# A change to a kernel

A Trainium2 kernel in raw Bass. Each change is traced through the code before it is run; then its result is given, and at the end why.

## The inputs

From the reference program:

~~~python
D_MODEL = 1024
BATCH = 1
SEQ = 256
DEPTH = 1
CONV_A_WIDTH = 512
CONV_A_K = 3
DN_HEADS = 8
DN_DK = 128
DN_DV = 128
DN_CONV_K = 5
CHUNK = 64
DN_QK = DN_HEADS * DN_DK
DN_VW = DN_HEADS * DN_DV
N_BRANCH = 2
D_FF = 2816
N_MOD = 9
EPS = 1e-6
SPLIT_SIZES = (
    CONV_A_WIDTH,
    CONV_A_WIDTH,
    CONV_A_WIDTH,
    2 * DN_QK + DN_VW,
    DN_VW,
    4 * DN_HEADS,
    N_BRANCH * D_MODEL,
)
IN_COLS = sum(SPLIT_SIZES)
SPLIT_OFFSETS = tuple(int(v) for v in np.cumsum(SPLIT_SIZES)[:-1])
DEPTH_2 = 2
N_META = 16
RMS_EPS = 1e-6
D_FF_2 = 4 * D_MODEL
N_EVEN = (DEPTH_2 + 1) // 2
N_ODD = DEPTH_2 // 2
RWKV_HEAD = 64
RWKV_WIDTH = D_MODEL // 2
RWKV_HEADS = RWKV_WIDTH // RWKV_HEAD
DECAY_RANK = 64
ICLR_RANK = 64
GATE_RANK = 128
GN_EPS = RWKV_HEAD * 1e-5
POOL_WIDTH = D_MODEL - RWKV_WIDTH
POOL_WINDOWS = (2, 4, 8, 16)
POOL_GROUPS = len(POOL_WINDOWS)
POOL_GROUP_W = POOL_WIDTH // POOL_GROUPS
EVEN_IN = SHIFT_WIDTH + POOL_WIDTH
DIFF_HEADS = 8
SUBLN_EPS = 1e-5
def setup_inputs(seed=0):
    out = dict(first_inputs(seed))
    for name, value in second_inputs(seed + 1).items():
        if name != "x":
            out[name + "_2"] = value
    return out
def setup_inputs(seed=0):
    import zlib
    import numpy as np
    out = dict(_drawn_inputs(seed))
    spreads = {}
    factors = {'norm_ffn1': 4.367,
     'dn_norm': 35.334,
     'norm_ffn2': 29.41,
     'ev_w_up_2': 2.985,
     'ev_a0_2': 3.246,
     'ev_k_k_2': 102.653,
     'ev_ln_b_2': 3.651,
     'norm_mix': 3.01}
    for name, (base, spread) in spreads.items():
        noise = np.random.default_rng([zlib.crc32(name.encode()), seed]).standard_normal(out[name].shape)
        drawn = base * np.exp(spread * noise) if base else spread * noise
        out[name] = __import__('jax').numpy.asarray(drawn.astype(out[name].dtype))
    for name, factor in factors.items():
        out[name] = (out[name] * factor).astype(out[name].dtype)
    return out
~~~

## The kernel

This version passes the check below. Parts that the changes do not touch are left out, as marked.

~~~python
from contextlib import ExitStack
import numpy as np
import concourse.bass as bass
from concourse import mybir
F32 = mybir.dt.float32
F32R = mybir.dt.float32r
ALU = mybir.AluOpType
ACT = mybir.ActivationFunctionType
AX = mybir.AxisListType
P = 128
D = 1024
DT = D // P
T1 = 256
META = 16
T2 = T1 + META
# ... lines 16 to 19 left out
HEADS = 8
SLAB_K = 8
SLAB_N = 256
RING = 4
LANDED = 16
# ... lines 25 to 48 left out
class Section:
    def __init__(self, name, pairs, kts, pick, rs=1, taker="dve", ada0=None, flat=False):
        self.name, self.pairs, self.kts, self.pick, self.rs = name, pairs, kts, pick, rs
        self.g = len(kts)
        self.ada0, self.flat = ada0, flat
        self.taker, self.r0, self.s0, self.o0, self.t0, self.other = taker, 0, 0, 0, 0, None
class Plan:
    def __init__(self):
        self.sections = []
        self.raw = []
        self.s = self.o = 0
        self.taken = {"act": 0, "dve": 0}
    def add(self, sec, between=()):
        sec.r0, sec.s0, sec.o0 = len(self.raw), self.s, self.o
        sec.t0 = self.taken[sec.taker]
# ... lines 64 to 80 left out
def by_cols(name, kts, layer=0, c0=0):
# ... lines 82 to 103 left out
    return pick
EV_ORDER = (6, 2, 3, 0, 1, 4, 5)
# ... lines 106 to 112 stand in the diff
ADA_IN_MIX = (UPFRONT + BESIDE_UP) // 2
ADA_LATE = UPFRONT + BESIDE_UP + BESIDE_CA
# ... lines 115 to 117 left out
def make_plan():
# ... lines 119 to 123 left out
    S = {}
    def add(name, pairs, pick, kts=K8, between=(), **kw):
        S[name] = plan.add(Section(name, pairs, kts, pick, **kw), between)
# ... lines 127 to 140 left out
    late = ADA_SLABS - ADA_LATE
# ... lines 142 to 159 left out
    for r, (sec, n, g) in enumerate(plan.raw):
# ... lines 161 to 180 left out
def rope():
# ... lines 182 to 184 left out
def constants():
# ... lines 186 to 198 left out
    place, cols, at0 = {}, [], 0
# ... lines 200 to 214 left out
def build(nc, t, plan, S, const_cols, place):
    with ExitStack() as ctx:
        def sb(name, shape, dt=F32, c=ctx):
            return c.enter_context(nc.sbuf_tensor(name, shape, dt))
# ... lines 219 to 236 left out
        raw = sb("raw", [P, RING, SLAB_K, SLAB_N])
        w_at = nc.sbuf_base
        w_hi = sb("w_hi", [P, 2, SLAB_K, SLAB_N], F32R)
        w_lo = sb("w_lo", [P, 2, SLAB_K, SLAB_N], F32R)
# ... lines 241 to 243 left out
        x_hi = sb("x_hi", [P, DT, T2], F32R)
        x_lo = sb("x_lo", [P, DT, T2], F32R)
# ... lines 246 to 256 left out
        stat = sb("stat", [P, 4, T2])
        root_junk = sb("root_junk", [P, 1])
        c_act = sb("c_act", [P, DT])
        banks = [ctx.enter_context(nc.psum_tensor(f"bank{i}", [P, 512], F32)) for i in range(8)]
        def const(name, rows=P):
            a, b = place[name]
            return cst[0:rows, a:b]
# ... lines 264 to 274 left out
        raw_used = sem("raw_used")
        hi_done = sem("hi_done")
        slab_done = sem("slab_done")
        act_took = sem("act_took")
        dve_took = sem("dve_took")
# ... lines 280 to 284 left out
        def link(eng, who, ins):
            steps[who] += 1
            ins.then_inc(step[who], 1)
            eng.wait_ge(step[who], steps[who])
# ... lines 289 to 358 left out
        def act_pairs(act, sec, take, peeled=1, ahead=False, whole=True):
# ... lines 360 to 371 left out
        def dve_pairs(dve, sec, take, between=None, ahead=False, whole=True):
# ... lines 373 to 386 left out
        def keep_busy(stationary, moving, times, bank=7):
            for _ in range(times):
                nc.tensor.matmul(banks[bank][:, 0:moving.shape[-1]], stationary, moving, start=True, stop=True)
        def pe_pairs(pe, sec, xh, xl, L, after=None, norm=None, tile_ready=None, U=2, busy=0, begun=(), by_tiles=False, busy_bank=7, lead=None):
# ... lines 391 to 433 left out
        KA = SLAB // ADA_N
        def dve_ada(dve, blk, b, half, r, r_at, landed, k0=0, k1=KA, odd=stat_odd):
# ... lines 436 to 469 left out
        norm_count, mid_count, lo_count, hi_count, add_count = [0], [0], [0], [0], [0]
        n_add = sem("n_add")
        n_sq, n_sum, n_ms, n_y, n_mid, n_hi, n_lo = (sem(x) for x in ("n_sq", "n_sum", "n_ms", "n_y", "n_mid", "n_hi", "n_lo"))
        def root_tables(act):
            nc.scalar.activation(root_junk[:], col("eps_row", 0), ACT.Abs_reciprocal_sqrt)
        def inverse_root(dve, act_wait, act_done, ms, y, tmp, out, ms_wait=None, between=None):
# ... lines 476 to 483 left out
        class Norm:
            def __init__(self, src, L, a_cols, b_cols=None, prep=None, dst=None, add_to=None, folded=False):
# ... lines 486 to 494 left out
            def square(self, act, u, sq):
                nc.scalar.activation(sq[:, 2 * u:2 * u + 2], self.src[:, 2 * u:2 * u + 2], ACT.Square).then_inc(n_sq, 1)
# ... lines 497 to 502 left out
                        nc.tensor.matmul(banks[6][:, 0:self.L], const("ones"), sq[:, k], start=k == 0, stop=False)
                pe.wait_ge(n_sq, 4 * self.q + u + 1)
                for k in (2 * u, 2 * u + 1):
                    mm = nc.tensor.matmul(banks[6][:, 0:self.L], const("ones"), sq[:, k], start=k == 0, stop=k == DT - 1)
# ... lines 507 to 516 left out
            def root_on_act(self, act, L=None):
                self.rooted_on_act, L = True, L or self.L
                sums = banks[6][:, 0:L]
                act.wait_ge(n_sum, self.q + 1)
                nc.scalar.activation(stat[:, 1, 0:L], sums, ACT.Abs_reciprocal_sqrt, bias=col("eps_row", 0), scale=1.0 / D).then_inc(n_y, 1)
                nc.scalar.activation(stat[:, 0, 0:L], sums, ACT.Identity, bias=col("eps_row", 0), scale=1.0 / D).then_inc(n_ms, 1)
            def root_on_dve(self, dve):
                self.rooted_on_dve, L = True, self.L
                inverse_root(dve, n_y, self.q + 1, stat[:, 0, 0:L], stat[:, 1, 0:L], stat[:, 2, 0:L], stat[:, 3, 0:L], n_ms)
            def on_act(self, act, mid=None, between=None, between_at=0):
# ... lines 527 to 537 left out
            def on_dve(self, dve, mid=None):
# ... lines 539 to 558 left out
            def wait_tile(self, eng, k):
                eng.wait_ge(n_lo, self.lo0 + k + 1)
            def wait_scaled(self, eng, k):
                eng.wait_ge(n_mid, self.mid0 + k + 1)
        class LateNorm(Norm):
            def __init__(self, src, L, a_cols):
                Norm.__init__(self, src, L, a_cols)
                self.add0 = add_count[0]
                add_count[0] += 3
            def on_act(self, act, mid=None, between=None):
                for k in range(DT):
                    nc.scalar.activation(x_of(self.L)[0][:, k, 0:self.L], self.src[:, k], ACT.Identity, bias=0.0, scale=self.a_cols(k)).then_inc(n_hi, 1)
            def on_dve(self, dve, mid=None):
                for k in range(DT):
                    dve.wait_ge(n_hi, self.hi0 + k + 1)
                    nc.vector.scalar_tensor_tensor(out=x_of(self.L)[1][:, k, 0:self.L], in0=self.src[:, k], scalar=self.a_cols(k),
                                                   in1=x_of(self.L)[0][:, k, 0:self.L].bitcast(F32), op0=ALU.mult, op1=ALU.subtract).then_inc(n_lo, 1)
# ... lines 576 to 578 left out
            def add_squares(self, dve, sq, n):
                half = (4, 2, 1)[n]
                if n:
                    dve.wait_ge(n_add, self.add0 + n)
                else:
                    dve.wait_ge(n_sq, 4 * self.q + 4)
                nc.vector.tensor_tensor(sq[:, 0:half], sq[:, 0:half], sq[:, half:2 * half], ALU.add).then_inc(n_add, 1)
            def one_total(self, pe, sq):
                pe.wait_ge(n_add, self.add0 + 3)
                nc.tensor.matmul(banks[6][:, 0:self.L], const("ones"), sq[:, 0], start=True, stop=True).then_inc(n_sum, 1)
            def squared_on_dve(self, dve, rr):
# ... lines 590 to 595 stand in the diff
                    out=scale_col[:], in0=mod[:, 8 * scale:8 * scale + 8], scalar=1.0, in1=col(w_name, 0, 8), op0=ALU.add, op1=ALU.mult))
            return (lambda k: scale_col[:, k:k + 1]), (lambda k: mod[:, 8 * shift + k:8 * shift + k + 1]), prep
        h1 = h[:, :, META:T2]
        norm_ffn1 = Norm(h1, T1, *modulation("norm_ffn1", 0, 1))
# ... lines 600 to 617 left out
        def opening_dve(dve):
            dve.wait_ge(vec_in, 16)
            dve.wait_ge(c_ready, 1)
            def slab(a):
                blk, half = a // 2, a % 2
                dve_ada(dve, blk, blk % 2, half, a, a, LANDED * (a // RING + 1), odd=odd0[0][:])
# ... lines 624 to 650 left out
        class Chain:
            def __init__(self, tag):
                self.p_zero, self.p_ready, self.p_done, self.yu_ready, self.y_half, self.y_mid, self.y_done, self.whole_zero, self.whole_diag, self.whole_done = (
                    sem(f"{x}_{tag}") for x in ("p_zero", "p_ready", "p_done", "yu_ready", "y_half", "y_mid", "y_done", "whole_zero", "whole_diag", "whole_done"))
                self.grown = {"p": 0, "y": 0, "yu": 0, "mid": 0, "diag": 0, "whole": 0, "zero": 0, "clear": 0, "half": 0}
        class Inverse:
            def __init__(self, a_t, x, y, prod, whole, nh, C, flip, on, p_banks=(0, 1), y_banks=(4, 5)):
# ... lines 658 to 810 left out
            def __init__(self, parts, store):
                self.pairs = [(sec, n) for sec, pairs in parts for n in pairs]
                self.store = store
                self.done = {"pe": 0, "act": 0, "dve": 0}
                self.t0 = self.pairs[0][0].t0
            def slab(self, p):
                sec, n = self.pairs[p]
                return sec, 0, numbers(sec, None, 0, n, 0)
# ... lines 819 to 865 left out
            def on_dve(self, dve, upto):
                for m in range(self.done["dve"], upto):
                    if m % 4 == 3 and m // 4 + 2 < len(self.pairs):
                        split_lo(dve, self.slab(m // 4 + 2))
                self.done["dve"] = upto
        def swiglu(ups, down, gate, norm, then, first=False):
# ... lines 872 to 888 left out
                    def _(sp):
                        if first:
                            opening_sp(sp)
                        load_to(sp, down.r0 + 12 + RING)
# ... lines 893 to 908 left out
                        def square(i, u, U):
                            taken(act, down, None, u, 0)
                            then.square(act, u, sq)
# ... lines 912 to 1021 left out
        half_done, half_took, spilled = sem("half_done"), sem("half_took"), sem("spilled")
# ... lines 1023 to 1037 left out
            def _(sp):
                sp.dma_start(w_ba[:], t["w_ba"]).then_inc(small, 16)
                sp.dma_start(heads_row[:], t["heads"]).then_inc(small, 16)
                load_to(sp, S["qkv"].r0 + 12 + RING)
# ... lines 1042 to 1232 left out
                nc.tensor.matmul(banks[6][:, 256:288], const("ones")[0:1], heads_row[:].rearrange("p a b c -> p (a b c)"),
                                 start=True, stop=True).then_inc(ba_sem, 1)
# ... lines 1235 to 1248 left out
                                mm = nc.tensor.matmul(banks[6][:, 32 + 16 * d + 8 * c:40 + 16 * d + 8 * c], const("ones"), g_log[:, c, d], start=True, stop=True)
# ... lines 1250 to 1256 left out
                                mm = nc.tensor.matmul(banks[7][:, at0:at0 + 1], k_sq[:, m % 2, j, c * P:(c + 1) * P], const("ones")[:, 0:1], start=True, stop=True)
# ... lines 1258 to 1293 left out
            def _(sp):
                load_to(sp, S["gates1"].r0 + 1 + RING)
# ... lines 1296 to 1603 left out
            def _(sp):
                sp.wait_ge(spilled, 16 * 8)
                sp.dma_start(four(zt[:]), stored_tiles(0)).then_inc(z_in, 16)
                sp.dma_start(four(gate[:, 0:DT]), stored_tiles(4)).then_inc(gate_in, 16)
                load_to(sp, S["w_out"].r0 + 4 + RING)
            @block.scalar
            def _(act):
                def square(n):
                    if n >= 2:
                        act.wait_ge(on_sum, n - 1)
                    nc.scalar.activation(osq[:, 2 * (n % 2):2 * (n % 2) + 2], o_sum[:, 2 * n:2 * n + 2], ACT.Square)
                    nc.scalar.activation(qsq[:, 2 * (n % 2):2 * (n % 2) + 2], q_t[:, 2 * n:2 * n + 2], ACT.Square, scale=0.128).then_inc(on_sq, 1)
# ... lines 1616 to 1664 left out
                    nc.tensor.matmul(out, const("ones"), osq[:, 2 * (n % 2):2 * (n % 2) + 2], start=True, stop=False)
                    nc.tensor.matmul(out, const("ones"), qsq[:, 2 * (n % 2):2 * (n % 2) + 2], start=False, stop=True).then_inc(on_sum, 1)
# ... lines 1667 to 1739 left out
        def g_row(layer, k):
            return lambda ft: col("norm_g_2", (layer * 4 + k) * DT + ft)
        class BothNorms(Norm):
            def __init__(self, sq_both, sq_meta, n_sq2):
                Norm.__init__(self, h, T2, None, folded=True)
                add_count[0] += 2
                self.sq_both, self.sq_meta, self.n_sq2 = sq_both, sq_meta, n_sq2
# ... lines 1747 to 1757 left out
                        nc.tensor.matmul(banks[5][:, 0:META], const("ones"), self.sq_meta[:, k], start=k == 0, stop=k == DT - 1)
# ... lines 1759 to 1762 left out
                    nc.tensor.matmul(banks[6][:, 0:T1], const("ones"), sq[:, k], start=k == 0, stop=False)
                for k in (0, 1):
                    nc.tensor.matmul(banks[5][:, META:T2], const("ones"), self.sq_both[:, k], start=k == 0, stop=False)
                pe.wait_ge(n_sq, 4 * self.q + 4)
                for k in (6, 7):
                    mm = nc.tensor.matmul(banks[6][:, 0:T1], const("ones"), sq[:, k], start=False, stop=k == DT - 1)
# ... lines 1769 to 1771 left out
                    nc.tensor.matmul(banks[5][:, META:T2], const("ones"), self.sq_both[:, k], start=False, stop=k == DT - 1)
# ... lines 1773 to 1781 left out
            def on_act(self, act, mid, between):
                self.root_on_act(act, T1)
                between()
                act.wait_ge(q["ms2"], 1)
                nc.scalar.activation(stat[:, 1], stat[:, 0], ACT.Abs_reciprocal_sqrt, bias=col("eps_row", 0)).then_inc(q["y2"], 1)
                Norm.on_act(self, act, mid)
# ... lines 1788 to 1840 left out
        with nc.Block() as block:
            @block.sync
            def _(sp):
                sp.dma_start(w_up[:], t["ev_ups"][:, 0]).then_inc(q["ev_small"], 16)
                sp.dma_start(g_up[:], t["ev_ups"][:, 1]).then_inc(q["ev_small"], 16)
                load_to(sp, S["ev_u"].r0 + 2 + RING)
# ... lines 1847 to 1960 left out
            def _(pe):
# ... lines 1962 to 1979 left out
                def beside_u(i, n, U):
                    if n == 0:
                        pe.wait_ge(q["kk_ms"], 1)
                        pe.wait_ge(q["sh_done"], VAL2 + 1)
                        for c in range(3):
                            C = min(P, T2 - c * P)
# ... lines 1986 to 2037 left out
        with nc.Block() as block:
            @block.sync
            def _(sp):
                sp.dma_start(pool_wc[:], t["pool_w"]).then_inc(m["pw"], 16)
# ... lines 2042 to 2218 left out
            def _(act):
                def square(c):
                    C = min(P, T2 - c * P)
                    act.wait_ge(m["d2"], c + 1)
                    if c:
                        act.wait_ge(m["ms"], c)
                    nc.scalar.activation(dev2[0:C], dev[0:C, c], ACT.Square).then_inc(m["d2_sq"], 1)
                def root(c):
                    C = min(P, T2 - c * P)
# ... lines 2228 to 2233 left out
                def outputs(c):
                    C = min(P, T2 - c * P)
# ... lines 2236 to 2272 left out
            def _(dve):
# ... lines 2274 to 2331 left out
                def solved(c):
                    C = min(P, T2 - c * P)
                    dve.wait_ge(m["ww"], c + 1)
                    nc.vector.tensor_copy(w_r[0:C], banks[1][0:C]).then_inc(m["ww_out"], 1)
                def right_side(c):
                    C = min(P, T2 - c * P)
                    dve.wait_ge(m["rr"], c + 1)
                    nc.vector.tensor_copy(rhs_r[0:C], banks[0][0:C]).then_inc(m["rr_out"], 1)
                def centred(c):
                    C = min(P, T2 - c * P)
# ... lines 2342 to 2346 left out
                def variance(c):
                    C = min(P, T2 - c * P)
# ... lines 2349 to 2351 left out
                def normed(c):
                    C = min(P, T2 - c * P)
# ... lines 2354 to 2441 left out
        def plain(sec, xh, xl, dst, before=None, norm=None, then=None, L=T2, store=None, begun=()):
            late_then = isinstance(then, LateNorm)
            with ExitStack() as c, nc.Block() as block:
                uid[0] += 1
                tile = lambda name, n=L: sb(f"{name}{uid[0]}", [P, DT, n], c=c)
                mid = tile("mid", before.L if before else L) if before or norm else None
                sq = tile("sq") if norm else None
                @block.sync
                def _(sp):
                    load_to(sp, sec.r0 + sec.pairs * sec.g + RING)
                    if store:
                        store(sp, norm)
# ... lines 2454 to 2477 left out
                def _(dve):
                    if before:
                        before.on_dve(dve, mid)
                    dve_pairs(dve, sec, lambda i, u, U: norm.fold(dve, u, sq) if norm else None)
                    if norm:
                        norm.on_dve(dve, mid)
                @block.tensor
                def _(pe):
# ... lines 2486 to 2490 left out
                    if then and not late_then:
                        for u in range(4):
                            then.total(pe, u, sq)
        def mixer_out(sec, layer, tag, hs, L, xh=x_hi, xl=x_lo, begun=()):
            with ExitStack() as c:
                out = sb(f"mixed{tag}", [P, DT, L], c=c)
                norm, then = Norm(out, L, g_row(layer, 1), add_to=hs, folded=True), LateNorm(hs, L, g_row(layer, 2))
# ... lines 2498 to 2509 stand in the diff
                hid_lo = sb(f"mh_lo{layer}", [P, FF2T, pitch], F32R, c)[:, :, 0:L]
                relu = sb(f"relu{layer}", [P, 2, 2, L], c=c)
                sq = sb(f"relu2{layer}", [P, 2, 2, L], c=c)
                mid = over_x[:, 1, :, 0:L]
                s_sq, s_hi, s_lo = (sem(f"{x}{layer}") for x in ("mlp_sq", "mlp_hi", "mlp_lo"))
                with nc.Block() as block:
                    @block.sync
                    def _(sp):
                        load_to(sp, down.r0 + down.pairs * down.g + RING)
                        if store:
                            store(sp, norm)
                    @block.scalar
                    def _(act):
# ... lines 2523 to 2537 left out
                        act_pairs(act, up, take, ahead=True, whole=False)
                        split_hi_ahead(act, down)
                        take(None, up.pairs - 1, 1)
                        def square(i, u, U):
                            taken(act, down, None, u, 0)
# ... lines 2543 to 2549 stand in the diff
                    @block.vector
                    def _(dve):
                        dve.sem_inc(s_lo, 2)
                        before.on_dve(dve)
                        def low_part(i, u, U):
                            b, n = u % 2, at(i, U, u)
                            dve.wait_ge(s_hi, n + 1)
                            nc.vector.tensor_tensor(hid_lo[:, bass.ds(n * 2, 2)], sq[:, b], hid_hi[:, bass.ds(n * 2, 2)].bitcast(F32), ALU.subtract).then_inc(s_lo, 1)
                            if i is None and u == 14:
                                before.squared_on_dve(dve, rr[:])
                        def add_squares(i, u, U):
                            if i is None and u == 13:
                                before.add_squares(dve, squares, 0)
                            if i is None and u == 14:
                                before.add_squares(dve, squares, 1)
                                before.add_squares(dve, squares, 2)
# ... lines 2566 to 2568 left out
                        def scaled(i, u, U):
                            norm.fold(dve, u, squares)
                            outputs_ready(dve, down, None, u, 0)
                            for j in range(2):
# ... lines 2573 to 2579 stand in the diff
                            if i is None and u == 14:
                                before.one_total(pe, squares)
# ... lines 2582 to 2601 stand in the diff
        v_at = sb("v_at", [P, 3, HEADS, P], c=at_)
        by_sin = sb("by_sin", [P, 2, 2, T2], c=at_)
        turning = sb("turning", [P, P + 2 * T2], c=at_)
        rotate, cos_t, sin_t = turning[:, 0:P], turning[:, P:P + T2], turning[:, P + T2:P + 2 * T2]
        prob = sb("prob", [P, 2, 2, T2], c=at_)
# ... lines 2607 to 2612 stand in the diff
        lam_row = sb("lam_row", [1, 4, 64], c=at_)
# ... lines 2614 to 2620 stand in the diff
        names = ("sq", "sum", "ms", "y", "mid", "hi", "lo")
        b_ = {n: sem("b_" + n) for n in names}
        GROUPS, UNITS, STREAMED = 4, 2 * HEADS, 12
        units = [(head, qt) for head in range(HEADS) for qt in range(2)]
        woven = [S[f"od_{x}{g}"] for g in range(GROUPS) for x in "qkv"] + [S["od_out"]]
        slots = range(-4, UNITS + 6)
# ... lines 2627 to 2632 stand in the diff
        def score_banks(n):
            return (4, 5) if n > STREAMED and n % 2 else (2, 3)
# ... lines 2635 to 2638 left out
        def slab(p):
            return woven[p], 0, numbers(woven[p], None, 0, 0, 0)
        def target(g, kind, j):
            return q_at[:, 2 * g + j] if kind == 0 else k_at[:, 2 * g + j]
        def kept(kind):
# ... lines 2644 to 2649 left out
        with nc.Block() as block:
            @block.sync
            def _(sp):
                sp.dma_start(turning[:], t["turning"]).then_inc(a["turn"], 16)
                sp.dma_start(lam_row[:], t["od_lambda_2"]).then_inc(a["lam"], 16)
                load_to(sp, S["od_out"].r0 + 1 + RING)
            @block.tensor
            def _(pe):
                def quarter(m):
                    p, j, k0 = m // 4, m // 2 % 2, 4 * (m % 2)
                    sec, _, (r, r_at, s, s_at, _) = slab(p)
                    cols = kept(p % 3)
                    if m % 4 == 0:
                        pe.wait_ge(raw_used, r + 1 + RING)
                        if p == 0:
                            keep_busy(w_hi[:, s_at % 2, 0, 0:P], w_hi[:, s_at % 2, 1], FIRST_BUSY)
                    if k0 == 0 and p:
                        if j:
                            taken(pe, woven[p - 1], None, 0, 0)
                        else:
                            pe.wait_ge(a["half_took"], p)
# ... lines 2671 to 2677 stand in the diff
                        nc.tensor.matmul(out, hi, x_lo[:, k, cols], start=False, stop=False)
# ... lines 2679 to 2684 stand in the diff
                    if kind:
                        pe.wait_ge(a["rope"], 4 * g + 2)
                    elif g:
                        pe.wait_ge(a["v_out"], 2 * g)
                    n = T2 - kept(kind).start
                    for j in range(2):
                        pe.wait_ge(a["by_sin"], 4 * g + 2 * kind + j + 1)
                        nc.tensor.matmul(banks[4 + j][:, 0:n], rotate, by_sin[:, kind, j, 0:n], start=True, stop=True).then_inc(a["rot"], 1)
                def rows_of_values(g):
                    half_took = 3 * g + 3
# ... lines 2695 to 2706 left out
                def scores(n):
                    head, qt, C, K = dims(n)
# ... lines 2709 to 2718 left out
                def transposed_weights(n):
                    head, qt, C, K = dims(n)
# ... lines 2721 to 2727 left out
                def weighted_values(n):
                    head, qt, C, K = dims(n)
# ... lines 2730 to 2748 left out
                    nc.tensor.matmul(sum_bank(g)[:].rearrange("p (j n) -> p j n", j=2), const("ones"), asq[:], start=True, stop=True).then_inc(b_["sum"], 1)
# ... lines 2750 to 2762 left out
                for s in slots:
# ... lines 2764 to 2767 left out
                        scores(s)
                    if s in SUMMED:
# ... lines 2770 to 2775 stand in the diff
                        transposed_weights(s - 2)
# ... lines 2777 to 2787 left out
                        begin_out()
# ... lines 2789 to 2794 stand in the diff
                def turn_products(g, kind, j):
                    p = 3 * g + kind
                    half_ready(dve, p, j)
                    if g == 0 and kind == 0 and j == 0:
# ... lines 2799 to 2808 stand in the diff
                    for j in range(2):
                        dve.wait_ge(a["rot"], 4 * g + 2 * kind + j + 1)
                        if j:
                            taken(dve, woven[p], None, 0, 0)
                        else:
                            dve.wait_ge(a["half_took"], p + 1)
                        y = target(g, kind, j)
                        nc.vector.tensor_tensor(y, y, banks[4 + j][:, 0:n], ALU.add).then_inc(a["rope"], 1)
                def unit(n):
                    now, before = 0 <= n < UNITS, 0 <= n - 1 < UNITS
                    if now:
                        head, qt, C, K = dims(n)
                        b = n % 2
                        two = [banks[x] for x in score_banks(n)]
# ... lines 2823 to 2827 left out
                    if before:
                        _, _, C1, K1 = dims(n - 1)
                        b1 = (n - 1) % 2
                        m_ = smx[0:C1, b1]
                    if now:
                        dve.wait_ge(step["dve"], masked)
                        for comp in range(2):
# ... lines 2835 to 2841 stand in the diff
                        dve.wait_ge(step["dve"], inverse)
                        weight = mark("dve", nc.vector.tensor_tensor(m_[:, 8:9], m_[:, 7:8], lam[0:C1], ALU.mult))
                        if n >= 3:
                            dve.wait_ge(u_["tr"], n - 2)
                        first = mark("dve", nc.vector.tensor_scalar(attn[0:C1, b1, 0:K1], prob[0:C1, b1, 0, 0:K1], m_[:, 6:7], None, ALU.mult))
                    if before:
                        dve.wait_ge(step["dve"], max(first, weight))
                        nc.vector.scalar_tensor_tensor(out=attn[0:C1, b1, 0:K1], in0=prob[0:C1, b1, 1, 0:K1], scalar=m_[:, 8:9], in1=attn[0:C1, b1, 0:K1],
                                                       op0=ALU.mult, op1=ALU.add).then_inc(u_["attn"], 1)
# ... lines 2851 to 2853 left out
                def normed(g):
                    inverse_root(dve, b_["y"], g + 1, art[:, g % 2], art[:, 2 + g % 2], art[:, 4], art[:, 5])
                    nc.vector.scalar_tensor_tensor(out=both(o_at, g), in0=both(o_at, g), scalar=sub_w[:], in1=art[:, 5], op0=ALU.mult, op1=ALU.mult).then_inc(b_["mid"], 1)
# ... lines 2857 to 2874 stand in the diff
                        if i == 2:
# ... lines 2876 to 2880 left out
                        mean_square(SUMMED[s])
# ... lines 2882 to 2889 stand in the diff
                            turned(g, 1)
                        if i and 3 * g + i + 1 < len(woven):
                            split_lo(dve, slab(3 * g + i + 1))
                    for group in ROOTED.get(s - 1, ()):
                        normed(group)
                    for group in ROOTED.get(s - 2, ()):
                        low(group)
            @block.scalar
            def _(act):
# ... lines 2899 to 2901 left out
                def copy_values(g, j):
                    half_ready(act, 3 * g + 2, j)
                    if g:
                        act.wait_ge(a["vr"], 2 * g)
                    nc.scalar.activation(v_t2[:, j], banks[j][:, 0:T2], ACT.Copy).then_inc(act_took if j else a["half_took"], 1)
# ... lines 2907 to 2915 stand in the diff
                    act.wait_ge(u_["nmax"], n + 1)
                    if n >= 2:
# ... lines 2918 to 2924 stand in the diff
                    act.wait_ge(u_["tr"], n + 1)
                    if n >= 2:
                        act.wait_ge(u_["pv"], n - 1)
                    for kt in range(qt + 2):
                        R = min(P, K - kt * P)
                        ins = nc.scalar.activation(attn_tr[0:R, n % 2, kt, 0:C], banks[6][0:R, kt * P:kt * P + C], ACT.Copy)
                    ins.then_inc(u_["tr_out"], 1)
                def head_out(head):
# ... lines 2933 to 2936 left out
                    act.wait_ge(u_["o_out"], head + 1)
                    nc.scalar.activation(asq[:, head % 2], o_at[:, head], ACT.Square).then_inc(b_["sq"], 1)
                def root(g):
                    act.wait_ge(b_["ms"], g + 1)
                    nc.scalar.activation(art[:, 2 + g % 2], art[:, g % 2], ACT.Abs_reciprocal_sqrt).then_inc(b_["y"], 1)
# ... lines 2942 to 2950 stand in the diff
                        value_rows(s // 4)
# ... lines 2952 to 2955 left out
                    if 0 <= s - 2 < UNITS:
# ... lines 2957 to 2962 stand in the diff
                        root(group)
# ... lines 2964 to 2967 left out
                        split_next(3 * g + 2)
# ... lines 2969 to 2974 stand in the diff
                norm.wait_tile(sp, k)
                sp.dma_start(t["out"][:, k], h1[:, k]).then_inc(stored, 16)
            sp.wait_ge(stored, 16 * DT)
        mlp(S["mlp1_1"], S["mlp2_1"], 1, before_mlp, lambda: None, h1, T1, store)
# ... lines 2979 to 2987 left out
    plan, S = make_plan()
# ... lines 2989 to 3011 left out
~~~

## The check

Each version is built for the chip and then run in the instruction-level simulator with its race detector on. The run must end, and the outputs must be finite and agree with the reference within bounds. A version can fail by a data race, a semaphore race, a deadlock, NaN or inf, wrong values, a read of memory that it has not written, or a refusal by the build. The simulator fills memory that was never written with NaN and refuses most reads of bytes that still belong to an earlier tile. The race detector takes semaphore waits and drains, with what follows from them, as order. Queue order serves between TensorE's matmuls and transposes, except in the row-tile case below; on another engine it does not order a compute instruction's write after an earlier compute instruction's read, whatever the distance. It also counts as data races, when nothing orders them, two engines on one PSUM bank and 32-partition quadrant, reads included; two matmuls from different row tiles of one tiling mode into one bank and quadrant; and two Pool instructions in which different Q7 cores both read or both write the same 16 partitions, the cores being counted from each operand's start partition. A wait on an engine's compute instruction covers its earlier compute instructions. Most reads of SBUF or PSUM bytes last written under another tensor's name are refused, padding included.

## Change 1, to the kernel above

~~~diff
--- before.py
+++ after.py
@@ -106,7 +106,7 @@
 NEEDED = P
 GAP_BUSY, LATE_BUSY, FIRST_BUSY, TAIL_BUSY = 40, 32, 20, 8
 LEVEL_BUSY, STEP_BUSY, END_BUSY = 12, 8, 24
-UP_BUSY, RECURRENT_BUSY = 28, 50
+UP_BUSY, RECURRENT_BUSY, SEAM_BUSY = 28, 50, 12
 X_BEFORE = 112
 OPEN_BUSY = (2, 5, 9, 7, 3)
 ADA_SLABS, UPFRONT, BESIDE_UP, BESIDE_CA = 36, 8, FF1T, 2
@@ -590,6 +590,10 @@
                 L = self.L
                 inverse_root(dve, n_y, self.q + 1, stat[:, 0, 0:L], stat[:, 1, 0:L], stat[:, 2, 0:L], stat[:, 3, 0:L], n_ms)
                 link(dve, "dve", nc.vector.tensor_tensor(rr, stat[:, 3, 0:L], stat[:, 3, 0:L], ALU.mult))
+        class AttentionNorm(LateNorm):
+            def __init__(self, src, L, a_cols):
+                LateNorm.__init__(self, src, L, a_cols)
+                lo_count[0] -= DT
         def modulation(w_name, shift, scale):
             def prep(dve):
                 link(dve, "dve", nc.vector.scalar_tensor_tensor(
@@ -2498,12 +2502,13 @@
                 plain(sec, xh, xl, out, norm=norm, then=then, L=L, begun=begun)
             return then
         def mlp(up, down, layer, before, make_then, hs, L, store=None):
-            whole = ExitStack()
-            out = sb(f"down_out{layer}", [P, DT, L], c=whole)
+            kept, whole = ExitStack(), ExitStack()
+            out = sb(f"down_out{layer}", [P, DT, L], c=kept)
             squares = sb(f"late_sq{layer}", [P, DT, L], c=whole)
             rr = sb(f"late_rr{layer}", [P, L], c=whole)
             norm = Norm(out, L, g_row(layer, 3), add_to=hs, folded=True)
             then = make_then()
+            late = isinstance(then, AttentionNorm)
             with ExitStack() as c:
                 pitch = -(-L // 64) * 64
                 hid_hi = sb(f"mh_hi{layer}", [P, FF2T, pitch], F32R, c)[:, :, 0:L]
@@ -2543,7 +2548,7 @@
                             norm.square(act, u, squares)
                         act_pairs(act, down, square, ahead=True)
                         norm.on_act(act)
-                        if then:
+                        if then and not late:
                             for u in range(4):
                                 norm.wait_tile(act, 2 * u + 1)
                                 then.square(act, u, squares)
@@ -2573,7 +2578,10 @@
                                 ins = nc.vector.tensor_tensor(out[:, 2 * u + j], out_bank(down, u, j)[:, 0:L], rr[:], ALU.mult)
                             ins.then_inc(dve_took, 1)
                         dve_pairs(dve, down, scaled, ahead=True)
-                        norm.on_dve(dve, mid)
+                        if late:
+                            norm.root_on_dve(dve)
+                        else:
+                            norm.on_dve(dve, mid)
                     @block.tensor
                     def _(pe):
                         def one_total(i, u, U):
@@ -2582,20 +2590,24 @@
                         pe_pairs(pe, up, *x_of(L), L, one_total, norm=before)
                         pe_pairs(pe, down, hid_hi, hid_lo, L, tile_ready=lambda k: pe.wait_ge(s_lo, 2 + k // 2 + 1))
                         norm.total(pe, 3, squares)
-                        if then:
+                        if late:
+                            keep_busy(hid_hi[:, 0, 0:P], hid_hi[:, 1, 0:T1], SEAM_BUSY)
+                        elif then:
                             keep_busy(hid_hi[:, 0, 0:P], hid_hi[:, 1, 0:T1], GAP_BUSY)
                             for u in range(4):
                                 then.total(pe, u, squares)
             whole.close()
+            if late:
+                return then, norm, out, kept
+            kept.close()
             return then
         before_mlp = mixer_out(S["ev_out"], 0, "0", h, T2, begun=POOL_TILES)
-        before_attention = mlp(S["mlp1_0"], S["mlp2_0"], 0, before_mlp, lambda: Norm(h, T2, g_row(1, 0)), h, T2)
+        before_attention, mlp_norm, mlp_out, mlp_kept = mlp(S["mlp1_0"], S["mlp2_0"], 0, before_mlp, lambda: AttentionNorm(h, T2, g_row(1, 0)), h, T2)
         end_of_stage()
         LAM_INIT = float(0.8 - 0.6 * np.exp(-0.3))
         od = ExitStack()
         o_hi, o_lo = (sb(n, [P, HEADS, T1], F32R, od) for n in ("o_hi", "o_lo"))
         at_ = ExitStack()
-        mid_od = sb("mid_od", [P, DT, T2], c=at_)
         q_at, o_at = (sb(n, [P, HEADS, T1], c=at_) for n in ("q_at", "o_at"))
         k_at = sb("k_at", [P, HEADS, T2], c=at_)
         v_t2 = sb("v_t2", [P, 2, T2], c=at_)
@@ -2607,6 +2619,8 @@
         attn = sb("attn", [P, 2, T2], c=at_)
         attn_tr = sb("attn_tr", [P, 2, 3, P], c=at_)
         smx = sb("smx", [P, 2, 10], c=at_)
+        cos_k, sin_k = (sb(n, [P, T2], c=at_) for n in ("cos_k", "sin_k"))
+        root_q, root_k = (sb(n, [P, 4], c=at_) for n in ("root_q", "root_k"))
         asq = sb("asq", [P, 2, T1], c=at_)
         art = sb("art", [P, 6, 2, T1], c=at_)
         sub_w = sb("sub_w", [P, 1], c=at_)
@@ -2614,7 +2628,7 @@
         lam_p = sb("lam_p", [1, 2, 64], c=at_)
         lam_s = sb("lam_s", [1, 4], c=at_)
         lam = sb("lam", [P, 1], c=at_)
-        names = ("turn", "lam", "lam_x", "lam_e", "lam_mm", "half_done", "half_took", "by_sin", "rot", "rope", "vr", "v_out")
+        names = ("turn", "lam", "lam_x", "lam_e", "lam_mm", "half_done", "half_took", "by_sin", "rot", "rope", "vr", "v_out", "x_low", "root", "root_mm", "root_col", "turn_k")
         a = {n: sem("a_" + n) for n in names}
         names = ("sc", "mask", "max", "nmax", "exp", "p0", "attn", "tr", "tr_out", "pv", "o_out")
         u_ = {n: sem("u_" + n) for n in names}
@@ -2627,6 +2641,7 @@
         SUMMED = {8: 0, 12: 1, 16: 2, 19: 3}
         ROOTED = {8: (0,), 16: (1, 2), 19: (3,)}
         OUT_BEGUN = 6
+        ROOT_COLUMNS = [(META, P), (META + P, P), (0, P), (P, P), (2 * P, META)]
         def dims(n):
             head, qt = units[n]
             return head, qt, P, META + (qt + 1) * P
@@ -2671,7 +2686,7 @@
                     out = banks[j][:, 0:T2 - cols.start]
                     for k in range(k0, k0 + 4):
                         if p == 0 and j == 0:
-                            before_attention.wait_tile(pe, k)
+                            pe.wait_ge(a["x_low"], k + 1)
                         hi = w_hi[:, s_at % 2, k, j * P:(j + 1) * P]
                         lo = w_lo[:, s_at % 2, k, j * P:(j + 1) * P]
                         nc.tensor.matmul(out, hi, x_hi[:, k, cols], start=k == 0, stop=False)
@@ -2679,6 +2694,11 @@
                         mm = nc.tensor.matmul(out, lo, x_hi[:, k, cols], start=False, stop=k == 7)
                     if k0:
                         mm.then_inc(slab_done if j else a["half_done"], 1)
+                def root_columns():
+                    pe.wait_ge(a["root"], 1)
+                    for n, (t0, size) in enumerate(ROOT_COLUMNS):
+                        mm = nc.tensor.matmul(banks[6][0:size, 300 + n:301 + n], stat[0:1, 3, t0:t0 + size], const("ones")[0:1, 0:1], start=True, stop=True)
+                    mm.then_inc(a["root_mm"], 1)
                 def rotated(g, kind):
                     if g == 0 and kind == 0:
                         pe.wait_ge(a["turn"], 16)
@@ -2770,6 +2790,10 @@
                         group_sum(SUMMED[s])
                     if STREAMED < s < UNITS + 2:
                         keep_busy(w_hi[:, woven[11].s0 % 2, 0, 0:P], w_hi[:, woven[11].s0 % 2, 1], TAIL_BUSY, 1)
+                    if s == -3:
+                        before_attention.one_total(pe, mlp_out)
+                    if s == -1:
+                        root_columns()
                     if s < STREAMED:
                         quarter(first + 1)
                     if 0 <= s - 2 < UNITS:
@@ -2789,6 +2813,11 @@
                     if s == -1:
                         pe.wait_ge(a["lam_x"], 2)
                         nc.tensor.matmul(banks[6][:, 0:1], const("ones")[0:1], lam_s[0:1, 3:4], start=True, stop=True).then_inc(a["lam_mm"], 1)
+            @block.gpsimd
+            def _(pool):
+                sec, g, (r, r_at, s, s_at, landed) = slab(1)
+                pool.wait_ge(hi_done, s + 1)
+                nc.gpsimd.tensor_tensor(w_lo[:, s_at % 2], raw[:, r_at % RING], w_hi[:, s_at % 2].bitcast(F32), ALU.subtract).then_inc(raw_used, 1)
             @block.vector
             def _(dve):
                 scale = 64 ** -0.5
@@ -2799,10 +2828,13 @@
                         dve.wait_ge(a["turn"], 16)
                     if g:
                         dve.wait_ge(a["rot"], 4 * (g - 1) + 2 * kind + j + 1)
+                    if g == 0 and kind == 1 and j == 0:
+                        dve.wait_ge(a["turn_k"], 2)
                     cols = kept(kind)
                     n = T2 - cols.start
-                    nc.vector.tensor_tensor(by_sin[:, kind, j, 0:n], banks[j][:, 0:n], sin_t[:, cols], ALU.mult).then_inc(a["by_sin"], 1)
-                    nc.vector.tensor_tensor(target(g, kind, j), banks[j][:, 0:n], cos_t[:, cols], ALU.mult).then_inc(dve_took if j else a["half_took"], 1)
+                    cos_x, sin_x = (cos_k, sin_k) if kind else (cos_t, sin_t)
+                    nc.vector.tensor_tensor(by_sin[:, kind, j, 0:n], banks[j][:, 0:n], sin_x[:, cols], ALU.mult).then_inc(a["by_sin"], 1)
+                    nc.vector.tensor_tensor(target(g, kind, j), banks[j][:, 0:n], cos_x[:, cols], ALU.mult).then_inc(dve_took if j else a["half_took"], 1)
                 def turned(g, kind):
                     n = T2 - kept(kind).start
                     p = 3 * g + kind
@@ -2835,7 +2867,7 @@
                             ins = nc.vector.reduce_max(smx[0:C, b, comp:comp + 1], two[comp][0:C, 0:K], AX.X)
                         top = mark("dve", ins)
                         dve.wait_ge(step["dve"], top)
-                        nc.vector.tensor_scalar(smx[0:C, b, 2:4], smx[0:C, b, 0:2], -scale, None, ALU.mult).then_inc(u_["nmax"], 1)
+                        nc.vector.tensor_scalar(smx[0:C, b, 2:4], smx[0:C, b, 0:2], root_q[0:C, 2 + qt:3 + qt], None, ALU.mult).then_inc(u_["nmax"], 1)
                     if before:
                         dve.wait_ge(u_["exp"], n)
                         inverse = mark("dve", nc.vector.reciprocal(m_[:, 6:8], m_[:, 4:6]))
@@ -2857,18 +2889,45 @@
                 def low(g):
                     dve.wait_ge(b_["hi"], g + 1)
                     nc.vector.tensor_tensor(both(o_lo, g), both(o_at, g), both(o_hi, g).bitcast(F32), ALU.subtract).then_inc(b_["lo"], 1)
-                before_attention.on_dve(dve, mid_od)
-                split_lo(dve, slab(1))
+                def residual_and_low():
+                    for n in range(DT + 4):
+                        if n < DT:
+                            nc.vector.scalar_tensor_tensor(out=mlp_out[:, n], in0=mlp_out[:, n], scalar=mlp_norm.a_cols(n), in1=stat[:, 3],
+                                                           op0=ALU.mult, op1=ALU.mult).then_inc(n_mid, 1)
+                        k = n - 2
+                        if 0 <= k < DT:
+                            dve.wait_ge(n_mid, mlp_norm.mid0 + k + 1)
+                            nc.vector.tensor_tensor(h[:, k], h[:, k], mlp_out[:, k], ALU.add).then_inc(n_lo, 1)
+                        k = n - 4
+                        if k >= 0:
+                            dve.wait_ge(n_hi, before_attention.hi0 + k + 1)
+                            nc.vector.scalar_tensor_tensor(out=x_lo[:, k], in0=h[:, k], scalar=before_attention.a_cols(k), in1=x_hi[:, k].bitcast(F32),
+                                                           op0=ALU.mult, op1=ALU.subtract).then_inc(a["x_low"], 1)
+                def root_of_keys():
+                    inverse_root(dve, n_y, before_attention.q + 1, stat[:, 0], stat[:, 1], stat[:, 2], stat[:, 3], n_ms)
+                    dve.sem_inc(a["root"], 1)
+                    nc.vector.tensor_tensor(sin_k[:], sin_t, stat[:, 3], ALU.mult).then_inc(a["turn_k"], 1)
+                    nc.vector.tensor_tensor(cos_k[:], cos_t, stat[:, 3], ALU.mult).then_inc(a["turn_k"], 1)
+                def root_columns_out():
+                    dve.wait_ge(a["root_mm"], 1)
+                    nc.vector.tensor_scalar(root_q[:, 0:2], banks[6][:, 300:302], scale, None, ALU.mult)
+                    nc.vector.tensor_scalar(root_q[:, 2:4], banks[6][:, 300:302], -scale, None, ALU.mult)
+                    nc.vector.tensor_copy(root_k[:, 0:2], banks[6][:, 302:304])
+                    nc.vector.tensor_copy(root_k[0:META, 2:3], banks[6][0:META, 304:305]).then_inc(a["root_col"], 1)
+                residual_and_low()
+                before_attention.add_squares(dve, mlp_out, 0)
                 dve.wait_ge(a["lam"], 16)
                 link(dve, "dve", nc.vector.tensor_tensor(lam_p[:], lam_row[:, 0:4:2], lam_row[:, 1:4:2], ALU.mult))
                 nc.vector.reduce_sum(lam_s[:, 0:2], lam_p[:], AX.X).then_inc(a["lam_x"], 1)
                 link(dve, "dve", nc.vector.tensor_scalar(sub_w[:], col("od_subln_w_2", 0), 1.0 - LAM_INIT, None, ALU.mult))
-                dve.wait_ge(a["lam_e"], 1)
-                link(dve, "dve", nc.vector.tensor_tensor(lam_s[:, 2:3], lam_s[:, 1:2], lam_s[:, 0:1], ALU.subtract))
-                nc.vector.tensor_scalar(lam_s[:, 3:4], lam_s[:, 2:3], -LAM_INIT, None, ALU.add).then_inc(a["lam_x"], 1)
+                def lam_of_exponentials():
+                    dve.wait_ge(a["lam_e"], 1)
+                    link(dve, "dve", nc.vector.tensor_tensor(lam_s[:, 2:3], lam_s[:, 1:2], lam_s[:, 0:1], ALU.subtract))
+                    nc.vector.tensor_scalar(lam_s[:, 3:4], lam_s[:, 2:3], -LAM_INIT, None, ALU.add).then_inc(a["lam_x"], 1)
                 for s in slots:
                     i, g = s % 4, s // 4 + 1
                     if s == 0:
+                        root_columns_out()
                         dve.wait_ge(a["lam_mm"], 1)
                         link(dve, "dve", nc.vector.tensor_copy(lam[:], banks[6][:, 0:1]))
                     if s < STREAMED:
@@ -2882,8 +2941,15 @@
                     if s < STREAMED:
                         if i == 0:
                             turn_products(g, 0, 0)
+                        if s == -4:
+                            before_attention.add_squares(dve, mlp_out, 1)
+                            before_attention.add_squares(dve, mlp_out, 2)
                         if i == 1:
                             turn_products(g, 0, 1)
+                        if s == -3:
+                            root_of_keys()
+                        if s == -2:
+                            lam_of_exponentials()
                         if i == 2:
                             turn_products(g, 1, 1)
                         if i == 3:
@@ -2907,9 +2973,12 @@
                 def value_rows(g):
                     two = lambda x: x.rearrange("p (a n) -> p a n", n=P)
                     act.wait_ge(a["vr"], 2 * g + 1)
-                    nc.scalar.activation(v_at[:, 0:2, 2 * g:2 * g + 2], banks[4][:].rearrange("p (c j n) -> p c j n", c=2, j=2), ACT.Copy).then_inc(a["v_out"], 1)
+                    act.wait_ge(a["root_col"], 1)
+                    for c in range(2):
+                        ins = nc.scalar.activation(v_at[:, c, 2 * g:2 * g + 2], two(banks[4][:, 2 * c * P:2 * (c + 1) * P]), ACT.Copy, scale=root_k[:, c:c + 1])
+                    ins.then_inc(a["v_out"], 1)
                     act.wait_ge(a["vr"], 2 * g + 2)
-                    nc.scalar.activation(v_at[0:META, 2, 2 * g:2 * g + 2], two(banks[5][0:META, 0:2 * P]), ACT.Copy).then_inc(a["v_out"], 1)
+                    nc.scalar.activation(v_at[0:META, 2, 2 * g:2 * g + 2], two(banks[5][0:META, 0:2 * P]), ACT.Copy, scale=root_k[0:META, 2:3]).then_inc(a["v_out"], 1)
                 def exponentials(n):
                     head, qt, C, K = dims(n)
                     b = n % 2
@@ -2918,7 +2987,7 @@
                         act.wait_ge(u_["attn"], n - 1)
                     for comp in range(2):
                         ins = nc.scalar.activation(prob[0:C, b, comp, 0:K], banks[score_banks(n)[comp]][0:C, 0:K], ACT.Exp, bias=smx[0:C, b, 2 + comp:3 + comp],
-                                                   scale=64 ** -0.5, accum_out=smx[0:C, b, 4 + comp:5 + comp])
+                                                   scale=root_q[0:C, qt:qt + 1], accum_out=smx[0:C, b, 4 + comp:5 + comp])
                     ins.then_inc(u_["exp"], 1)
                 def tr_copy(n):
                     head, qt, C, K = dims(n)
@@ -2942,9 +3011,13 @@
                 def high(g):
                     act.wait_ge(b_["mid"], g + 1)
                     nc.scalar.activation(both(o_hi, g), both(o_at, g), ACT.Copy).then_inc(b_["hi"], 1)
-                before_attention.on_act(act, mid_od, lambda: split_hi(act, slab(1)))
-                act.wait_ge(a["lam_x"], 1)
-                nc.scalar.activation(lam_s[:, 0:2], lam_s[:, 0:2], ACT.Exp).then_inc(a["lam_e"], 1)
+                for k in range(DT):
+                    act.wait_ge(n_lo, mlp_norm.lo0 + k + 1)
+                    nc.scalar.activation(x_hi[:, k], h[:, k], ACT.Identity, bias=0.0, scale=before_attention.a_cols(k)).then_inc(n_hi, 1)
+                    if k == 1:
+                        split_hi(act, slab(1))
+                    if k % 2:
+                        before_attention.square(act, k // 2, mlp_out)
                 for s in slots:
                     i, g = s % 4, s // 4 + 1
                     if i == 1 and 1 <= s <= STREAMED + 1:
@@ -2957,6 +3030,11 @@
                         tr_copy(s - 2)
                     if s < STREAMED and i in (1, 2):
                         split_next(3 * g + i - 1)
+                    if s == -3:
+                        before_attention.root_on_act(act)
+                    if s == -2:
+                        act.wait_ge(a["lam_x"], 1)
+                        nc.scalar.activation(lam_s[:, 0:2], lam_s[:, 0:2], ACT.Exp).then_inc(a["lam_e"], 1)
                     if s >= 4 and s % 2 == 0 and (s - 4) // 2 < HEADS:
                         head_out((s - 4) // 2)
                     for group in ROOTED.get(s, ()):
@@ -2969,6 +3047,7 @@
         at_.close()
         before_mlp = mixer_out(S["od_out"], 1, "1", h1, T1, o_hi, o_lo, range(OUT_BEGUN))
         od.close()
+        mlp_kept.close()
         stored = sem("stored")
         def store(sp, norm):
             for k in range(DT):
~~~

### Trace

1. The diff, in order.
 - SEAM_BUSY = 12.
 - AttentionNorm gives back DT of lo_count.
 - `mlp` keeps `out` in `kept`. In the late case only the root runs on DVE, and the squares and totals are skipped.
 - mid_od goes; cos_k, sin_k, root_q and root_k come, with semaphores x_low, root, root_mm, root_col and turn_k.
 - PE: quarter 0 waits x_low. `one_total` (bank 6, cols 0:272) is at s=-3, and `root_columns` (bank 6, cols 300:305) at s=-1.
 - Pool takes the low split of slab 1: w_lo, raw, w_hi, raw_used.
 - DVE: key rotation by cos_k/sin_k, score maxima by root_q, `residual_and_low`, `root_of_keys`, `root_columns_out`.
 - ACT: value rows scaled by root_k, exponentials by root_q, x_hi and squares, the root at s=-3, the lambda exponentials at s=-2.
 - `mlp_kept` closes after `od`.

2. Lifetime of mlp_out. `out` enters `kept` first, then squares and rr enter `whole`. `whole.close()` leaves `out` below the later tensors, and it closes after `od`. The nesting is last-in first-out. Layer 1 has then = None, so `kept.close()` runs at once. The name down_out0 stays the writer's name for every later read.

3. Is the residual correct and ordered? For n=0, mlp_out[:,0] is scaled by a column and stat[:,3], then n_mid rises. At n=2, k=0: wait n_mid ≥ mid0+1, add into h, n_lo+1. ACT waits n_lo ≥ lo0+1, writes x_hi[:,0], n_hi+1. At n=4 DVE waits n_hi and writes x_low 1. At n=11, k=7 gives x_low 8. DVE runs at most four tiles ahead of ACT and ACT needs only tile k, so there is no cycle. AttentionNorm's own low parts count on x_low, so the DT subtraction from lo_count matches the increments that are made.

4. Do the squares overwrite mlp_out too early? `square(act, k // 2, mlp_out)` runs at odd k after n_lo covers both tiles, hence after both residual adds have read them. `add_squares(0)` waits n_sq 4q+4. Calls 1 and 2 wait add0+1 and add0+2, and `one_total` waits add0+3. The sum is then in mlp_out[:,0]. This closes.

5. Root arithmetic. x is now h*a without the root. Keys get it through sin_k and cos_k, queries through root_q rows META+qt*P, values through root_k rows 0, P and 2P (16 rows). Column 300+n maps to ROOT_COLUMNS n: columns 300:302 are queries, 302:304 are keys, 304 is the short tail. The maximum commutes with a positive row factor, so bias and scale agree. Values stay consistent. The [P,1] scales on ACT are legal operands.

6. Can root waits cycle? PE at s=-3 issues quarter 3, then the total, then quarter 4. DVE's `add_squares` 1 and 2 at s=-4 need only quarter 1. ACT root waits n_sum, DVE then finishes the root, and PE waits a["root"] only at s=-1. No cycle shows. `dve.sem_inc(a["root"], 1)` follows inverse_root, whose end is left out. `squared_on_dve` reads its result immediately, so the passing caller already relies on a completed result.

7. Bank 6 at the seam of s=-1 and s=0. PE issues `root_columns` (root_mm+1) and, last in the same slot, the lambda matmul into banks[6][:, 0:1]. DVE at s=0 calls `root_columns_out()` first, waiting only root_mm ≥ 1, and reads banks[6] columns 300:305. The wait for lam_mm comes after those reads. Is the lambda matmul ordered against them? lam_x ≥ 2 comes from DVE at s=-2, so it does not hold the matmul back until the reads end. DVE's slot -1 waits on slab 2's products and on the rotations of slabs 0 and 1, and some lines that place the rotation on PE are left out. Printed edges give no order. The Trainium skill's PSUM page treats a TensorE write and a VectorE read of one bank and quadrant as a collision even at disjoint columns. This is a possible data race, open on the hidden rotation placement.

8. The Pool split: operands. `nc.gpsimd.tensor_tensor(w_lo[:, s_at % 2], raw[...], w_hi[...].bitcast(F32), ALU.subtract)` touches only SBUF. hi_done ≥ s+1 shows that ACT has written w_hi and that the raw slab has landed. The earlier user of this w_lo half ended in the previous block. The data operands are legal and written.

9. The Pool split: semaphore. It ends with `.then_inc(raw_used, 1)`. DVE's `split_lo(dve, slab(3 * g + i + 1))` still performs the rest; the replaced `split_lo(dve, slab(1))` shows the counter was previously driven by DVE in order. PE at m=4 (p=1) executes `pe.wait_ge(raw_used, r + 1 + RING)`. Let the count be V when slab 0 is split; the wait needs V+1. The candidates are Pool's slab 1 and DVE's slab 2. Is DVE's slab 2 held back until Pool ends?

10. Following it by hand: slab 2 is taken in DVE slot s=-3 (i=1, g=0). That slot first needs quarter 3 (`turn_products(0, 0, 1)`), then `root_of_keys`, which needs one_total. PE issues both before quarter 4, the first reader of slab 1. Reusing slab 0's weight half needs slab 0 finished, again quarter 3. So DVE's increment can raise raw_used from V to V+1 while Pool is still writing slab 1's half of w_lo, and PE's wait can be met by it. The printed lines hold no edge from Pool to DVE.

11. Effect beyond PE: the sync loader refills ring slots by the same count, so raw slot 1 could be judged free by DVE's increment. The middle slabs (for example p=5) are split by DVE alone. By then quarter 4's intended wait is past, so the fault lies at slabs 1 and 2. In real timing Pool starts early and probably ends first, yet that is timing and not order.

12. Remaining places. turn_k reaches 2 at s=-3, before the key products' first printed use at i=2. root_col is raised by the last copy out of the bank, and its wait on ACT covers earlier DVE writes of root_q and root_k. ROOT_COLUMNS fit bank 6. Pool's contention with DVE costs only time.

13. Weighing: step 10 is met at slot -3, before step 7's slot 0, and follows from printed waits. Step 7 is a second candidate, of the data race kind. The forecast is that the detector reports a semaphore race on raw_used, where Pool's and DVE's increments are unordered and either can meet PE's wait.

Verdict before the run: it fails with a semaphore race (chance of passing: 21 in 100).

### Result

The version failed with a semaphore race.

~~~text
SemaphoreRace: DVE (I-14932) increments semaphore 104:raw_used from 197 to 198 and is not ordered after SP (I-17802)'s wait for it >= 197, which can be met by Pool (I-14858) (incremented it to 197) and also by this update: on hardware the wait may pass after either.
~~~

## Trying a fix

Steps 9 to 11 found this: Pool's slab 1 split takes `raw_used` to 197, and DVE's slab 2 split, taking it to 198, is unordered after it. SP's `>= 197` refill wait is step 11's case. DVE's slab 2 split must wait for Pool's count.

~~~diff
--- before.py
+++ after.py
@@ -2928,6 +2928,6 @@
                     i, g = s % 4, s // 4 + 1
                     if s == 0:
+                        dve.wait_ge(a["lam_mm"], 1)
                         root_columns_out()
-                        dve.wait_ge(a["lam_mm"], 1)
                         link(dve, "dve", nc.vector.tensor_copy(lam[:], banks[6][:, 0:1]))
                     if s < STREAMED:
@@ -2956,4 +2956,6 @@
                             turned(g, 1)
                         if i and 3 * g + i + 1 < len(woven):
+                            if s == -3:
+                                dve.wait_ge(raw_used, slab(1)[2][0] + 1 + RING)
                             split_lo(dve, slab(3 * g + i + 1))
                     for group in ROOTED.get(s - 1, ()):
~~~

The new wait uses PE's own count for slab 1, so DVE's increment follows Pool's. Pool needs only ACT's `hi_done`, raised before the slots, so no cycle shows. The swap closes step 7's likely bank 6 race: DVE reads the root columns after the lambda matmul. No space is added. The remaining risk is a fault in left-out lines that the first one hid. Chance of passing: 77 in 100.

The patched version passed the check.

The run confirms that the two hunks together pass; neither ran alone, and the patched version was not run on a chip. The wait cures the `raw_used` fault by adding a real edge, and gives up any overlap of DVE's slab 2 split with Pool's slab 1 split. The `lam_mm` swap rests on left-out rotation lines: the run does not show that it was needed. No further place shows itself.

## Why change 1 failed

The rule is the check's: an increment that a wait for a count did not count, but that could also meet it, must be ordered after that wait or after the increments that it counted. Before the change DVE made both in its own order.

A chip could be harmed: the Trainium skill's overview calls engines independent and unsynchronised access to the same memory a real hazard. If DVE's increment came before Pool's, SP's wait could pass on it, and SP could refill raw bytes that Pool still reads; that the refill goes to slab 1's slot is inferred, since `load_to` is left out.

The trace in hindsight. The forecast was right; steps 9 and 10 decided it, by finding no edge from Pool to DVE.

Step 13 named PE's wait, but the reported wait is SP's, the route of step 11. PE's exposure follows from the printed lines but was not reported. Step 11's "raw slot 1" is likely wrong: with slab 1's target `r + 1 + RING` equal to 197, r = 192 and 192 % 4 = 0, if `r_at` follows r.

Step 7 rested on left-out rotation lines, and the runs do not settle it: the patched version puts the reads after `lam_mm`, and the old order was not run with the first fault mended. Step 6 leaned on the unprinted end of `inverse_root`.

To carry over. When one slab's work moves to another engine but keeps incrementing a shared counting semaphore, check for every waiter on that count, the loader included, that each increment its wait does not count, but that could also meet it, is ordered after that wait or after the increments that it counts.
